# A change to a kernel

A Trainium2 kernel in raw Bass. Each change is traced through the code before it is run; then its result is given, and at the end why.

## The inputs

From the reference program:

~~~python
D_MODEL = 1024
BATCH = 1
SEQ = 256
DEPTH = 2
MEM_LEN = 256
HEAD_DIM = 64
SELF_WIDTH = 3 * D_MODEL // 4
N_MOBA_HEADS = SELF_WIDTH // HEAD_DIM
N_DIFF_HEADS = SELF_WIDTH // (2 * HEAD_DIM)
N_MEM_HEADS = 4
MEM_WIDTH = N_MEM_HEADS * HEAD_DIM
A_IN = 3 * SELF_WIDTH + MEM_WIDTH
B_IN = SELF_WIDTH + MEM_WIDTH
D_FF = 4 * D_MODEL
MOBA_BLOCK = 256
MOBA_TOPK = 3
Q_BLOCK = 128
MOBA_Q_CHUNK = 32
ROPE_THETA = 10000.0
EPS = 1e-6
NEG = -1e30
N_A_LAYERS = DEPTH // 2
N_B_LAYERS = DEPTH - N_A_LAYERS
DEPTH_2 = 1
CHUNK = 64
MIX_WIDTH = D_MODEL
A_WIDTH = MIX_WIDTH // 2
B_WIDTH = MIX_WIDTH - A_WIDTH
A_HEADS = A_WIDTH // HEAD_DIM
B_HEADS = B_WIDTH // HEAD_DIM
KV_LATENT = 128
IDX_HEADS = 4
IDX_DIM = 32
TOPK_MAX = 256
NUM_BUCKETS = 32
MAX_DISTANCE = 128
ROPE_BASE = 10000.0
RMS_EPS = 1e-6
GN_EPS = 1e-5
FFN_HIDDEN = ((-(-(8 * D_MODEL) // 3) + 255) // 256) * 256
IN_WIDTH = sum(IN_SIZES)
IN_OFFSETS = [int(o) for o in np.cumsum(IN_SIZES)[:-1]]
def setup_inputs(seed=0):
    out = dict(first_inputs(seed))
    for name, value in second_inputs(seed + 1).items():
        if name != "x":
            out[name + "_2"] = value
    return out
def setup_inputs(seed=0):
    import zlib
    import numpy as np
    out = dict(_drawn_inputs(seed))
    spreads = {}
    factors = {'a_lambda': 3.282,
     'a_mem_norm': 8.0,
     'kv_norm': 4.868,
     'b_norm_attn': 8.0,
     'b_mem_norm': 8.0,
     'q_norm_w_2': 8.0,
     'k_norm_w_2': 8.0,
     'kv_norm_w_2': 6.984,
     'rel_bias_2': 5.981,
     'ret_gn_w_2': 7.887,
     'ret_gn_b_2': 6.938,
     'norm2_w_2': 4.229}
    for name, (base, spread) in spreads.items():
        noise = np.random.default_rng([zlib.crc32(name.encode()), seed]).standard_normal(out[name].shape)
        drawn = base * np.exp(spread * noise) if base else spread * noise
        out[name] = __import__('jax').numpy.asarray(drawn.astype(out[name].dtype))
    for name, factor in factors.items():
        out[name] = (out[name] * factor).astype(out[name].dtype)
    return out
~~~

## The kernel

This version passes the check below. Parts that the changes do not touch are left out, as marked.

~~~python
from contextlib import ExitStack
import math
import numpy as np
import concourse.bass as bass
from concourse import mybir
F32 = mybir.dt.float32
F32R = mybir.dt.float32r
BF16 = mybir.dt.bfloat16
I32 = mybir.dt.int32
ACT = mybir.ActivationFunctionType
ALU = mybir.AluOpType
AX_X = mybir.AxisListType.X
P = 128
TOK = 256
NT = TOK // P
D = 1024
KT = D // P
DH = 64
COLS = 512
UK = 4
RING = 4
FRING = 3
AHEAD = 3
SELF = 768
DFF = 4096
CHUNKS = DFF // COLS
FFN = 2816
FCHUNK = 256
FCHUNKS = FFN // FCHUNK
# ... lines 30 to 44 left out
SMALL = 292
MOVES = {}
GAINS = ["a_mem_norm", "b_mem_norm", "a_norm_attn", "a_norm_mlp", "kv_norm", "b_norm_attn",
# ... lines 48 to 54 stand in the diff
    a = np.arange(half, dtype=np.float32)
    ten = np.float32(10000.0)
    out = {}
# ... lines 58 to 74 left out
def build(nc, A, out):
    UNITS = []
    def unit(w, rows, cols, nk=UK, gain=None):
# ... lines 78 to 83 left out
        else:
            at, parts = 0, []
# ... lines 86 to 89 left out
        un.n, un.nk, un.parts, un.gain = n, nk, parts, gain
        UNITS.append(un)
        return len(UNITS) - 1
    def chunk_units(w, cols, gain=None):
        return [unit(w, h * UK * P, cols, gain=None if gain is None else GAINS.index(gain) * KT + UK * h)
                for h in range(2)]
    STEPS = []
    count = Step()
    count.t, count.hi, count.chunk, count.s, count.o, count.resid = 0, 0, 0, 0, 0, 0
    count.rstd, count.rope, count.exp, count.relu2, count.osq, count.ss = 0, 0, 0, 0, 0, 0
    count.decayed, count.w, count.dots, count.rope_read = 0, 0, 0, 0
    count.up, count.inverse, count.sums = 0, 0, 0
    free = {}
    kinds = {}
    def add(kind):
        st = Step()
        kinds[kind] = kinds.get(kind, -1) + 1
        st.kind, st.name = kind, f"{kind} {kinds[kind]}"
        STEPS.append(st)
        return st
    def program(engine):
        steps = list(STEPS)
        at = {st.name: st for st in STEPS}
# ... lines 113 to 117 left out
    with ctx:
        def sb(name, shape, dt=F32):
            return ctx.enter_context(nc.sbuf_tensor(name, shape, dt))
        def sem(name):
            return ctx.enter_context(nc.semaphore(name))
# ... lines 123 to 127 left out
        set_hi, set_lo = ([s[:, :, part, :] for s in sets] for part in range(2))
        o_nat = sb("o_nat", [P, NT, D])
        zq = sb("zq", [P, 2, NT, COLS])
# ... lines 131 to 134 left out
        wT = sb("wT", [P, 2, COLS])
        memkv = sb("memkv", [P, 2, COLS])
        rope1 = sb("rope1_sb", [P, NT, 4 * 32])
        rope2 = sb("rope2_sb", [P, NT, 4 * 32])
        ident = sb("ident", [P, P])
# ... lines 140 to 147 left out
        selmask = sb("selmask", [P, NT, TOK], BF16)
        stat = sb("stat", [P, STATS])
        newton = sb("newton", [P, 2, 16])
        newton_dve = sb("newton_dve", [P, 2, 16])
        minus_half = sb("minus_half", [P, 16])
# ... lines 153 to 159 stand in the diff
        relu_dots = wT[:, :, :].rearrange("p a b -> p (a b)").rearrange("p (h n) -> p h n", h=4)
        score = [o_nat[:, 0, SMALL + 4:SMALL + 4 + P], e[:, 1, COLS - TOK:COLS]]
        work = wT[:, 1, COLS - TOK:COLS]
        btoep = [memkv[:, :, :].rearrange("p a b -> p (a b)").rearrange("p (h n) -> p h n", h=4),
                 set_lo[1][:, 0:4, :].bitcast(F32)]
        fgb = qk[:, 16:20, :].rearrange("p a b -> p (a b)")
        gn = zq[:, 0, :, :]
# ... lines 167 to 172 stand in the diff
        biasvec = e[0:8, 1, :]
        grow = [qk[0:len(group) * KT, 23 - i, 0:P] for i, group in enumerate((GAINS[:FIRST], GAINS[FIRST:]))]
        ncol = [0]
# ... lines 176 to 179 left out
        pb = lambda n: ctx.enter_context(nc.psum_tensor(n, [P, 2, COLS], F32))
        Pp, Tp, Sp, Op = pb("proj"), pb("turn"), pb("score"), pb("outp")
        Pb, Tb, Sb, Ob = ([pair[:, i, :] for i in range(2)] for pair in (Pp, Tp, Sp, Op))
# ... lines 183 to 192 left out
        mul_done = sem("mul_done")
        t_full = sem("t_full")
        t_hi = sem("t_hi")
        t_evac = [sem(f"t_evac{i}") for i in range(2)]
# ... lines 197 to 203 left out
        o_full = sem("o_full")
        osq_done = sem("osq_done")
        o_evac = sem("o_evac")
        resid_done = sem("resid_done")
        ss_done = sem("ss_done")
        rstd_done = sem("rstd_done")
        up_copied = sem("up_copied")
        up_added = sem("up_added")
# ... lines 212 to 218 stand in the diff
        sel_done = sem("sel_done")
        kava_done = sem("kava_done")
        ka_done = sem("ka_done")
# ... lines 222 to 249 left out
        def turned(n):
            return t_evac[n % 2], n // 2 + 1
        def t_use():
            n = count.t
            count.t += 1
            return n
        def turn_operand(src, half, gains, ready, set_free, cols=None):
            use = [t_use(), t_use()]
            for b in range(2):
                st = add("turn_operand")
                st.src, st.half, st.gains, st.ready, st.set_free = src, half, gains, ready, set_free
                st.b, st.use, st.hi = b, use, count.hi
            count.hi += 2
            return use
        split_next = [0]
        def split(u):
            while split_next[0] <= u:
                st = add("split")
                st.u = split_next[0]
                split_next[0] += 1
        def multiply(u, lhs, k0, use, bank, start, stop, hold=False, tiles=range(NT)):
            st = add("multiply")
            st.u, st.lhs, st.k0, st.use, st.bank, st.start = u, lhs, k0, use, bank, start
            st.stop, st.freed, st.tiles = stop, [free[bank, t] for t in range(NT)] if start else None, tiles
            if not hold:
                split(u + AHEAD)
        def multiply_around(action, *a):
            multiply(*a, hold=True, tiles=[0])
            done = action()
            multiply(*a, hold=True, tiles=[1])
            return done
        def half_around(action, us, h, lhs, use, bank="P"):
# ... lines 282 to 284 left out
        def evacuate(u, pieces, scale, slot_free=None, silu=False, bank="P"):
# ... lines 286 to 292 left out
        def rope_chunk(u, slot, table, scale, slot_free, bank="P"):
# ... lines 294 to 315 left out
        tok = lambda t: slice(t * P, (t + 1) * P)
        def pairs(a, first, n, scale=1.0):
# ... lines 318 to 336 left out
        ITEMS = []
# ... lines 338 to 378 left out
        def inverse_use(st, summed=True):
# ... lines 380 to 393 left out
        def statistics(src, ready, factor=None, kind="plain"):
            first, st = add("square_sum"), add("statistics")
            st.src, st.ready, st.n, st.ss, st.rs = src, ready, count.rstd, col(2), col(2)
            first.st = st
            st.what, st.factor = kind, factor
            if kind == "final":
                st.ss2, st.r2 = col(2), col(2)
            st.sums = count.ss + 1
            count.ss += 3 if kind == "final" else 2
            count.rstd += 2 if kind == "final" else 1
            st.n_done = count.rstd
            return st
        g_at = lambda name: GAINS.index(name) * KT
# ... lines 407 to 418 left out
        def mul_chunk_half(us, h, lhs, uses, bank="P", mixed=()):
# ... lines 420 to 467 left out
        multiply(v0[0], 0, 0, x1[0], "P", True, False, hold=True, tiles=[0])
# ... lines 469 to 471 left out
        multiply(v0[0], 0, 0, x1[0], "P", True, False, hold=True, tiles=[1])
# ... lines 473 to 486 left out
        r1 = rope_chunk(qk1[1], 1, rope1, rs_x, zfree[1])
# ... lines 488 to 500 left out
            multiply(memB[h], 1, UK * h, m1[h], "P", h == 0, h == 1, hold=True, tiles=[t])
# ... lines 502 to 553 left out
        (uses_a, r), mkB = finish_attention(A["a_w_out"][0], d[8:12], o8, memB[1], 1, g_at("a_norm_mlp"), vneed,
                                            memory_keys)
        zfree[1] = mkB + 1
        def mlp_units(w_up, w_down):
            base = len(UNITS)
            up = lambda j: [unit(w_up, h * UK * P, [(j * COLS, COLS)]) for h in range(2)]
            down = lambda j: [unit(w_down, j * COLS, [(c * COLS, COLS)]) for c in range(2)]
            up(0)
            for j in range(CHUNKS - 1):
                up(j + 1)
# ... lines 564 to 571 stand in the diff
                st.freed = [[free[b, t] for t in range(NT)] for b in "OS"]
            up_first(base, 0, [0], use0)
# ... lines 574 to 581 stand in the diff
            st.freed = [free["P", t] for t in range(NT)]
            st.w = (w_up, w_down)
            split_next[0] += 4 * (CHUNKS - 1)
            count.up += 2 * CHUNKS
            for t in range(NT):
                free["P", t] = (up_added, count.up - 1)
            return stt, base
        def mlp_end(base, gain, scale):
            ul = base + 4 * CHUNKS - 2
            mlp_step = STEPS[-1]
            uset, xset = mlp_step.uset, mlp_step.hset
# ... lines 593 to 599 left out
        sc, base = mlp(A["a_w_up"][0], A["a_w_down"][0], 0, uses_a, r, g_at("a_norm_mlp"))
        a0, r1, last = mlp_end(base, None, sc)
# ... lines 602 to 604 left out
        k0 = chunk_units(wkv, [(0, 512)], "kv_norm")
# ... lines 606 to 622 left out
        mul_chunk_half(k0, 1, 0, xb, mixed=(m[0], m[1]))
# ... lines 624 to 661 left out
        (uses_a, r), _ = finish_attention(A["b_w_out"][0], c[8:12], o8, last, 1, g_at("b_norm_mlp"), v_all,
                                          lambda: None)
        st = add("late_loads")
        st.o = count.o
        sc, base = mlp(A["b_w_up"][0], A["b_w_down"][0], 0, uses_a, r, g_at("b_norm_mlp"))
        a0, r1, last = mlp_end(base, g_at("norm1_w_2"), sc)
        w = A["w_in_2"][0]
        at = 512 + SMALL
# ... lines 670 to 685 left out
        small.chunk, small.ss, small.rs = ev.chunk, col(2), col(2)
# ... lines 687 to 728 left out
            multiply(us[h], 0, UK * h, use[h], "P", h == 0, h == 1, hold=True, tiles=[t])
# ... lines 730 to 733 left out
        kava.use, kava.s, kava.ss, kava.rs = sn_use, s_use((kava_done, 1)), col(2), col(2)
# ... lines 735 to 770 left out
        qn.chunk, qn.ss, qn.rs = ev.chunk, col(16), col(16)
        split(qa[1] + AHEAD)
        last = retention_out(3)
        group = add("group_center")
        group.o, group.mu, group.va, group.rs = last[1], col(16), col(16), col(16)
# ... lines 776 to 783 left out
        st = add("gain_load")
        st.free = zfree[0]
# ... lines 786 to 801 left out
        multiply(ua, 1, UK, o2, "P", True, False, hold=True, tiles=[0])
# ... lines 803 to 805 left out
        multiply(ua, 1, UK, o2, "P", True, False, hold=True, tiles=[1])
# ... lines 807 to 816 left out
        uses_a, r = out_tail(ub, (uc, 1, 0, o1), (ud, 1, 0, o1), 0, g_at("norm2_w_2"))
        fbase = len(UNITS)
        gate_up = lambda j: [unit_gate(j, h) for h in range(2)]
# ... lines 820 to 828 left out
        def unit_fdown(j):
            return unit(A["w_down_2"][0], j * FCHUNK, [(0, D)], nk=2)
        gate_up(0)
        for j in range(FCHUNKS - 1):
# ... lines 833 to 849 stand in the diff
        slot, prev, fills = [], [], []
        owner, filled = [None] * RING, [0] * RING
        for u in range(N_UNITS):
            s = u % RING if u < fbase else (fbase + (u - fbase) % FRING) % RING
# ... lines 854 to 871 left out
        def _(sp):
            def load(u):
# ... lines 874 to 877 left out
                for src, ks, cs in UNITS[u].parts:
                    sp.dma_start(dst[:, ks, cs], src).then_inc(landed[slot[u]], 16)
            def load_half(u, i):
                src, ks, cs = UNITS[u].parts[i]
# ... lines 882 to 913 left out
            def load_constants():
                load_gains(sp, 1)
                def spread(dst, src):
# ... lines 917 to 955 left out
            last = STEPS[-1]
# ... lines 957 to 962 left out
        def _(pool):
# ... lines 964 to 980 left out
            for st in program("POOL"):
# ... lines 982 to 1006 left out
                elif st.kind == "statistics":
# ... lines 1008 to 1012 left out
                    ins.then_inc(rstd_done, 1)
                    if st.what == "final":
                        pool.wait_ge(ss_done, st.sums + 2)
                        behind(inverse_rms(st.r2, st.ss2, D))
                        pool.tensor_tensor(st.rs, st.rs, st.r2, ALU.mult).then_inc(rstd_done, 1)
                elif st.kind == "diff_norm":
                    pool.wait_ge(osq_done, st.items[1].osq)
                    inverse_rms(st.ors, st.oss, P).then_inc(inverse_done, 1)
                elif st.kind == "small_norm":
# ... lines 1022 to 1027 stand in the diff
                    pool.wait_ge(gn_landed, 32)
                    behind(pool.tensor_tensor(y, y, gn[:, 0, :], ALU.mult))
                    behind(pool.tensor_tensor(y, y, gn[:, 1, :], ALU.add))
                    pool.wait_ge(*st.st.gate)
                    pool.tensor_tensor(y, y, zq[:, 1, 0, :], ALU.mult).then_inc(ob_done, 1)
        @block.scalar
        def _(act):
            def split_hi(u):
# ... lines 1036 to 1043 left out
                if prev[u] is not None:
                    act.wait_ge(mul_done, 2 * prev[u] + 2)
                hi_blocks(u, range(UNITS[u].nk)).then_inc(hi_done, 1)
            def hi_blocks(u, ks):
                g = UNITS[u].gain
                if g is None:
                    ks = slice(ks[0], ks[-1] + 1)
                    return act.activation(shaped(whi, u)[:, ks, :], shaped(raw, u)[:, ks, :], ACT.Copy)
                act.wait_ge(gain_cols, 1 if g < FIRST * KT else 3)
                for k in ks:
                    ins = act.activation(shaped(whi, u)[:, k, :], shaped(raw, u)[:, k, :], ACT.Copy,
                                         scale=gcol[:, g + k:g + k + 1])
                return ins
            def split_hi_loop(u, j, j0, per):
                act.wait_ge(landed[slot[u]], j * 32 + (32 * fills[u] - 32 * j0))
                act.wait_ge(mul_done, j * (2 * per) + (2 * prev[u] + 2 - 2 * per * j0))
                act.activation(shaped(whi, u), shaped(raw, u), ACT.Copy).then_inc(hi_done, 1)
            def mlp_chunk(st, j, peel, last=False):
                u0 = st.base + 2 + AHEAD + (4 * peel)
                one = (lambda u: split_hi(u)) if isinstance(j, int) else (lambda u: split_hi_loop(u, j, peel, 4))
                one(u0)
                if peel:
                    act.wait_ge(mul_done, j * 8 + (2 * st.base + 4))
# ... lines 1067 to 1073 left out
            def copy_crosses(multiplied, pairs):
                for q, pair in enumerate(pairs):
                    act.wait_ge(mul_done, multiplied + (q + 1))
                    act.activation(crosses[q], pair[:, :, TOK:2 * TOK], ACT.Copy).then_inc(up_copied, 1)
            def squares_hi(st, j, k0):
                for q in range(2):
# ... lines 1080 to 1104 stand in the diff
            load_gains(act, 0)
            act.wait_ge(consts_made, 1)
            act.activation(junk1[:], ident[:], ACT.Copy).then_inc(act_warm, 1)
            act.wait_ge(act_warm, 1)
            for st in program("ACT"):
# ... lines 1110 to 1130 left out
                elif st.kind == "turn_operand":
                    b = st.b
                    n = st.use[b]
                    act.wait_ge(t_full, n + 1)
                    if st.set_free and b == 0:
                        act.wait_ge(mul_done, st.set_free)
# ... lines 1137 to 1147 left out
                elif st.kind == "evacuate":
# ... lines 1149 to 1154 left out
                    for i, ((a, b), dst) in enumerate(st.pieces):
                        ins = act.activation(dst(t), banks[st.bank][t][:, a:b], ACT.Silu if st.silu else ACT.Copy,
                                             scale=st.scale.rs[:, t:t + 1])
# ... lines 1158 to 1175 left out
                elif st.kind == "exps":
# ... lines 1177 to 1180 left out
                    for c in range(2):
                        dst = e[:, it.buf, c * it.n:(c + 1) * it.n]
                        src = Sb[c][:, it.at:it.at + it.n] if it.kind == "mem" else dst
                        ins = act.activation(dst, src, ACT.Exp, bias=it.nm[:, c:c + 1],
                                             scale=1.0 if it.kind == "mem" else -1.0, accum_out=it.rs[:, c:c + 1])
# ... lines 1186 to 1217 left out
                elif st.kind == "retention_scores":
                    act.wait_ge(s_full, st.s + 2)
                    for a in range(2):
                        n = TOK - a * P
                        if st.p > 1:
                            act.wait_ge(o_full, ret_out[st.p - 2] + 1)
# ... lines 1224 to 1232 left out
                elif st.kind == "query_norm":
                    for t in range(NT):
                        act.wait_ge(chunk_evac, 2 * st.chunk + t + 1)
                        act.activation(query_sq[:, t, :], zq[:, 0, t, :], ACT.Square).then_inc(qsq_done, 1)
# ... lines 1237 to 1240 left out
                elif st.kind == "shared_kv":
                    s = st.s[0]
                    act.wait_ge(s_full, s + 1)
                    for t in range(NT):
                        act.activation(sn[:, t, 1, 0:DH], Sb[s % 2][:, t * P:t * P + DH], ACT.Copy)
                        ins = act.activation(v[:, t, 512:512 + DH], Sb[s % 2][:, t * P + DH:t * P + P], ACT.Copy)
                    ins.then_inc(kava_done, 1)
                elif st.kind == "mlp":
                    copy_crosses(2 * (st.base + 1), (Op, Sp))
                    mlp_chunk(st, 0, 0)
                    with act.Fori(1, CHUNKS - 2) as j:
# ... lines 1252 to 1264 stand in the diff
                if pair is not None:
                    pe.wait_ge(*pair)
            def wait_turned(n):
                wait(turned(n - 1))
                wait(turned(n))
            def products(out_, hi, lo, wh, wl, start, stop):
# ... lines 1271 to 1273 left out
            def half_unit(u, t, lhs, k0, out_, start, stop, ks=range(UK)):
                n = UNITS[u].n
                wh, wl = shaped(whi, u), shaped(wlo, u)
                for k in ks:
                    ins = products(out_[:, 0:n], set_hi[lhs][:, k0 + k, tok(t)], set_lo[lhs][:, k0 + k, tok(t)],
                                   wh[:, k, :], wl[:, k, :], start and k == 0, stop and k == UK - 1)
                if ks[-1] == UK - 1:
                    ins.then_inc(mul_done, 1)
# ... lines 1282 to 1293 left out
            def warm_up(n):
                for _ in range(n):
                    pe.transpose(Ob[1][:, 0:P], ident[:], ident[:])
            def turn_gains(group):
                n = (FIRST, len(GAINS) - FIRST)[group] * KT
                pe.wait_ge(gains_landed[group], 16 * (n // KT))
                if group:
                    pe.wait_ge(gain_cols, 1)
                pe.transpose(Sb[gain_s[group] % 2][:, 0:n], grow[group], ident[0:n, 0:n]).then_inc(s_full, 1)
            def turn_bank(n, src, tiles):
                for i, k in enumerate(tiles):
                    for t in range(NT):
# ... lines 1306 to 1313 stand in the diff
                    cols = slice((2 * q + i) * P, (2 * q + i + 1) * P)
                    for k in range(UK):
                        moving = sets[hset][:, UK * h + k, :, :].rearrange("p s n -> p (s n)")
                        pe.matmul(pair[:, i, :], wh[:, k, cols], moving, start=h == 0 and k == 0, stop=False)
                for i in range(2):
                    cols = slice((2 * q + i) * P, (2 * q + i + 1) * P)
                    for k in range(UK):
                        ins = pe.matmul(pair[:, i, 0:TOK], wl[:, k, cols], set_hi[hset][:, UK * h + k, :],
                                        start=False, stop=h == 1 and k == UK - 1)
                ins.then_inc(mul_done, 1)
            def mlp_chunk(st, j, peel, first):
                u0 = st.base + 2 + 4 * peel
                at = lambda base, per: j * per + (base - per * peel)
                for h in range(2):
                    u = u0 + h
                    pe.wait_ge(lo_done, at(u + 1, 4))
                    for q, pair in enumerate((Pp, Tp)):
                        if h == 0 and first and q == 0:
                            for t in range(NT):
                                wait(st.freed[t])
                        elif h == 0 and not first:
                            pe.wait_ge(up_added, j * 2 + (st.up0 + q + 1))
                        up_pair(u, h, q, st.hset, pair)
                pe.wait_ge(up_lo, j * 2 + (st.up0 + 2))
                for c, b in enumerate("SO"):
                    u = u0 + 2 + c
                    pe.wait_ge(lo_done, at(u + 1, 4))
                    if first:
# ... lines 1342 to 1356 stand in the diff
                                           set_lo[st.uset][:, k0 + k, tok(t)],
# ... lines 1358 to 1395 stand in the diff
                    pe.wait_ge(consts_landed, CONSTS)
                    pe.matmul(Sb[bias_s[0] % 2][0:8, :], rel8, onehot, start=True, stop=True).then_inc(s_full, 1)
                elif st.kind == "turn_operand":
                    n = st.use[st.b]
                    if st.b == 0:
                        wait(st.ready)
                    if n >= 2:
# ... lines 1403 to 1408 stand in the diff
                    else:
                        wait_turned(st.use)
                    if st.u == 0 and 0 in st.tiles:
                        first_half(st.lhs, banks[st.bank])
# ... lines 1413 to 1417 left out
                    for t in st.tiles:
# ... lines 1419 to 1421 left out
                        if st.start:
                            wait(st.freed[t])
                        half_unit(st.u, t, st.lhs, st.k0, banks[st.bank][t], st.start, st.stop)
                elif st.kind == "turn_heads":
# ... lines 1426 to 1428 left out
                    wait(turned(n - 2))
                    for i, b in enumerate(st.blocks):
                        ins = pe.transpose(Tb[n % 2][:, i * P:(i + 1) * P], st.src[:, t, b * P:(b + 1) * P], ident[:])
                    ins.then_inc(t_full, 1)
                elif st.kind == "scores":
                    wait_turned(max(it.need for it in st.items))
                    for c in range(2):
                        wait(st.s_free[c])
# ... lines 1437 to 1461 left out
                elif st.kind == "attend":
# ... lines 1463 to 1467 left out
                    O = Ob[it.o % 2]
# ... lines 1469 to 1506 left out
                elif st.kind == "shared_kv":
                    wait_turned(st.use)
                    s, freed = st.s
                    wait(freed)
# ... lines 1511 to 1514 left out
                elif st.kind == "retention_scores":
                    wait_turned(st.use)
                    for c in range(2):
                        wait(st.s_free[c])
# ... lines 1519 to 1524 left out
                elif st.kind == "retention_out":
                    pe.wait_ge(*st.need)
                    pe.wait_ge(masked, 2 * st.p + 2)
                    wait(st.o_free)
                    for t in range(NT):
                        for c in range(2):
                            h = 2 * st.p + c
                            for a in range(t + 1):
                                n = TOK - a * P
                                wt = ret[st.p % 2][a][:, c * n + (t - a) * P:c * n + (t - a + 1) * P]
# ... lines 1535 to 1546 stand in the diff
        @block.vector
        def _(dve):
            chain = [0]
            def behind(ins):
# ... lines 1551 to 1553 left out
            def split_lo(u, hi=None):
                if u >= N_UNITS:
                    return
                if u < HALVED:
                    for i, (made, done) in enumerate(((hi_half, lo_half), (hi_done, lo_done))):
                        dve.wait_ge(made, u + 1)
                        lo_blocks(u, range(2 * i, 2 * i + 2)).then_inc(done, 1)
                    return
                dve.wait_ge(hi_done, u + 1 if hi is None else hi)
                lo_blocks(u, range(UNITS[u].nk)).then_inc(lo_done, 1)
            def lo_blocks(u, ks):
                g = UNITS[u].gain
                if g is None:
                    ks = slice(ks[0], ks[-1] + 1)
# ... lines 1568 to 1587 left out
            def square_relu(st, j, pairs, before=None):
                for q, pair in enumerate(pairs):
                    if before is not None:
                        dve.wait_ge(up_lo, before * 2 + (st.up0 + q + 1))
                    dve.wait_ge(up_copied, j * 2 + (st.up0 + q + 1))
                    dve.tensor_tensor(squares[q], pair[:, :, 0:TOK], crosses[q], ALU.add).then_inc(up_added, 1)
                for q in range(2):
                    dve.wait_ge(up_added, j * 2 + (st.up0 + q + 1))
                    dve.scalar_tensor_tensor(out=squares[q], in0=squares[q], scalar=0.0, in1=squares[q],
                                             op0=ALU.max, op1=ALU.mult).then_inc(up_squared, 1)
            def squares_lo(st, j, k0):
                for q in range(2):
                    dve.wait_ge(up_hi, j * 2 + (st.up0 + q + 1))
# ... lines 1601 to 1618 stand in the diff
                split_lo(u0, hi(u0))
                squares_lo(st, j, UK)
                split_lo(u0 + 1, hi(u0 + 1))
                square_relu(st, j + 1, (Pp, Tp), j)
                split_lo(u0 + 2, hi(u0 + 2))
# ... lines 1624 to 1637 stand in the diff
                halves = lambda ap: ap.rearrange("p (h x d) -> p h x d", x=2, d=DH // 2)
                whole = lambda ap: ap.rearrange("p (h d) -> p h d", d=DH)
                dve.scalar_tensor_tensor(out=whole(t1), in0=whole(src), scalar=scale, in1=cos, op0=ALU.mult,
                                         op1=ALU.mult)
                for i in range(2):
                    sin = st.table[:, t, 64 + 32 * i:96 + 32 * i].unsqueeze(1).broadcast_to([P, nh, DH // 2])
                    last = dve.scalar_tensor_tensor(out=halves(t2)[:, :, i, :], in0=halves(src)[:, :, 1 - i, :],
                                                    scalar=scale, in1=sin, op0=ALU.mult, op1=ALU.mult)
                return last
            def rope_from_bank(st):
                t = st.t
                if t == 0:
                    dve.wait_ge(rstd_done, st.scale.n_done)
# ... lines 1651 to 1654 left out
                dve.wait_ge(mul_done, 2 * st.u + t + 1)
                if st.slot_free and t == 0:
                    dve.wait_ge(t_full, st.slot_free)
# ... lines 1658 to 1671 left out
            spread = lambda ap, n: ap.unsqueeze(2).broadcast_to([P, ap.shape[1], n])
            for st in program("DVE"):
# ... lines 1674 to 1865 left out
                elif st.kind == "retention_out":
# ... lines 1867 to 1869 left out
                    for t in range(NT):
                        at = 512 + st.p * P
# ... lines 1872 to 1875 left out
                elif st.kind == "group_center":
                    dve.wait_ge(o_evac, st.o)
                    for t in range(NT):
# ... lines 1879 to 1881 left out
                        dve.tensor_tensor(y, y, spread(mu, DH), ALU.subtract).then_inc(yc_done, 1)
# ... lines 1883 to 1889 left out
                elif st.kind == "group_scale":
                    group = st.st
                    for t in range(NT):
                        y = heads_view(o_nat[:, t, 512:1024])
                        dve.tensor_tensor(y, y, spread(group.rs[:, 8 * t:8 * t + 8], DH), ALU.mult).then_inc(yn_done, 1)
# ... lines 1895 to 1898 left out
                    behind(dve.tensor_tensor(y, y, gn[:, 0, :], ALU.mult))
                    behind(dve.tensor_tensor(y, y, gn[:, 1, :], ALU.add))
                elif st.kind == "group_gate":
# ... lines 1902 to 1914 stand in the diff
                        dve.wait_ge(mul_done, 2 * st.u + i + 1)
                        xs = x[:, t, c * COLS:(c + 1) * COLS]
                        dve.scalar_tensor_tensor(out=xs, in0=bank_of["SO"[c]][t][:], scalar=st.rs.rs[:, t:t + 1],
                                                 in1=xs, op0=ALU.mult, op1=ALU.add).then_inc(resid_done, 1)
# ... lines 1919 to 1930 left out
~~~

## The check

Each version is built for the chip and then run in the instruction-level simulator with its race detector on. The run must end, and the outputs must be finite and agree with the reference within bounds. A version can fail by a data race, a semaphore race, a deadlock, NaN or inf, wrong values, a read of memory that it has not written, or a refusal by the build. The simulator fills memory that was never written with NaN and refuses most reads of bytes that still belong to an earlier tile. The race detector takes semaphore waits and drains, with what follows from them, as order. Queue order serves between TensorE's matmuls and transposes, except in the row-tile case below; on another engine it does not order a compute instruction's write after an earlier compute instruction's read, whatever the distance. It also counts as data races, when nothing orders them, two engines on one PSUM bank and 32-partition quadrant, reads included; two matmuls from different row tiles of one tiling mode into one bank and quadrant; and two Pool instructions in which different Q7 cores both read or both write the same 16 partitions, the cores being counted from each operand's start partition. A wait on an engine's compute instruction covers its earlier compute instructions. Most reads of SBUF or PSUM bytes last written under another tensor's name are refused, padding included.

## Change 1, to the kernel above

~~~diff
--- before.py
+++ after.py
@@ -48,7 +48,7 @@
          "b_norm_mlp", "norm1_w_2", "final_norm", "norm2_w_2"]
 FIRST = 3
 HALVED = 2
-WARM = (30, 18)
+WARM = (17, 21)
 def shape_tables():
     half = DH // 2
     pos = np.arange(TOK, dtype=np.float32)[:, None]
@@ -153,7 +153,6 @@
         junk1 = sb("junk1", [P, P], BF16)
         mem_nat = o_nat
         rel8 = rt[0:32, 1, 0:8]
-        hidden = zq[:, 0, :, :]
         crosses, squares = ([zq[:, s, q, :].rearrange("p (b n) -> p b n", b=2) for q in range(2)] for s in range(2))
         zs = o_nat[:, 0, 0:2 * SMALL].rearrange("p (t n) -> p t n", t=2)
         sn = o_nat[:, 1, 0:768].rearrange("p (t b n) -> p t b n", t=2, b=3)
@@ -167,6 +166,9 @@
         ret = [[rt[:, 0, :], rt[:, 1, 0:TOK]], [e[:, 0, :], e[:, 1, 0:TOK]]]
         query_sq = zq[:, 1, :, :]
         junk = wT[:, :, :].rearrange("p a b -> p (a b)").bitcast(BF16).rearrange("p (t n) -> p t n", t=NT)
+        ones = wT[:, 0, 0:P]
+        diagonal = wT[:, 1, 0:TOK]
+        scale_row = memkv[:, 0, 0:TOK]
         lamrow = rt[:, 0, 0:256].rearrange("p (a b d) -> p a b d", a=2, b=2)
         lamprod = rt[:, 0, 256:384].rearrange("p (a d) -> p a d", a=2)
         onehot = e[0:32, 0, :]
@@ -212,7 +214,12 @@
         up_squared = sem("up_squared")
         up_hi = sem("up_hi")
         up_lo = sem("up_lo")
-        relu2_done = sem("relu2_done")
+        ones_made = sem("ones_made")
+        diagonal_made = sem("diagonal_made")
+        gate_scaled = sem("gate_scaled")
+        hidden_made = sem("hidden_made")
+        hidden_hi_done = sem("hidden_hi_done")
+        hidden_lo_done = sem("hidden_lo_done")
         silu_done = sem("silu_done")
         dots_done = sem("dots_done")
         dots_used = sem("dots_used")
@@ -564,8 +571,7 @@
                 down(j)
             down(CHUNKS - 1)
             return base
-        def mlp(w_up, w_down, hset, use0, r1, gain):
-            base = mlp_units(w_up, w_down)
+        def first_units(base, hset, use0, r1, gain, kind):
             def up_first(u, h, qs, use):
                 st = add("up_first")
                 st.u, st.h, st.qs, st.use, st.hset = u, h, qs, use, hset
@@ -574,8 +580,12 @@
             use1 = turn_operand(x, 1, [(gain, hset, UK)], (resid_done, r1.r + 2), 0)[-1]
             up_first(base, 0, [1], use0)
             split(base + AHEAD)
-            stt = statistics(x, (resid_done, r1.r + 2), kind="square")
+            stt = statistics(x, (resid_done, r1.r + 2), kind=kind)
             up_first(base + 1, 1, [0, 1], use1)
+            return stt
+        def mlp(w_up, w_down, hset, use0, r1, gain):
+            base = mlp_units(w_up, w_down)
+            stt = first_units(base, hset, use0, r1, gain, "square")
             split(base + 1 + AHEAD)
             st = add("mlp")
             st.base, st.hset, st.uset, st.up0 = base, hset, 1 - hset, count.up
@@ -833,17 +843,13 @@
             gate_up(j + 1)
             unit_fdown(j)
         unit_fdown(FCHUNKS - 1)
-        use1 = multiply_around(lambda: turn_operand(x, 1, [(g_at("norm2_w_2"), 0, UK)], (resid_done, r.r + 2), 0)[-1],
-                               fbase, 0, 0, uses_a, "O", True, False)
-        split(fbase + AHEAD)
-        rs_f = statistics(x, (resid_done, r.r + 2))
-        multiply(fbase + 1, 0, UK, use1, "O", False, True)
-        for t in range(NT):
-            free["O", t] = (relu2_done, count.relu2 + t + 1)
+        rs_f = first_units(fbase, 0, uses_a, r, g_at("norm2_w_2"), "plain")
+        split(fbase + 1 + AHEAD)
+        st = add("spread_scale")
+        st.rs, st.use = rs_f, t_use()
         st = add("ffn")
-        st.base, st.uset, st.hset, st.t0, st.hi0 = fbase, 1, 0, count.t, count.hi
-        st.relu0, st.rs = count.relu2, rs_f
-        st.freed = {b: [free[b, t] for t in range(NT)] for b in "PSO"}
+        st.base, st.uset, st.hset, st.up0, st.spread = fbase, 1, 0, count.up, STEPS[-2].use
+        st.freed = [free["P", t] for t in range(NT)]
         st = add("store")
         st.u, st.rs, st.r = len(UNITS) - 1, rs_f, count.resid
         N_UNITS = len(UNITS)
@@ -1022,6 +1028,9 @@
                     inverse_of_sums(st, st.rs, st.ss, P)
                 elif st.kind == "shared_key_sum":
                     inverse_of_sums(st.st, st.st.rs, st.st.ss, DH)
+                elif st.kind == "spread_scale":
+                    pool.wait_ge(o_full, count.o)
+                    pool.memset(ones, 1.0).then_inc(ones_made, 1)
                 elif st.kind == "group_gate":
                     y = o_nat[:, 0, 512:1024]
                     pool.wait_ge(yn_done, 1)
@@ -1080,25 +1089,25 @@
                     act.wait_ge(up_squared, j * 2 + (st.up0 + q + 1))
                     act.activation(set_hi[st.uset][:, k0 + 2 * q:k0 + 2 * q + 2, :], squares[q], ACT.Copy)\
                        .then_inc(up_hi, 1)
-            def ffn_chunk(st, j, peel):
+            def ffn_chunk(st, j, peel, last=False):
                 u0 = st.base + 2 + AHEAD + 3 * peel
                 one = (lambda u: split_hi(u)) if isinstance(j, int) else (lambda u: split_hi_loop(u, j, peel, 3))
                 one(u0)
-                hidden_hi(st, j, 0, 1)
+                if peel:
+                    act.wait_ge(mul_done, j * 6 + (2 * st.base + 4))
+                hidden_hi(st, j, 0)
                 one(u0 + 1)
-                silu(st, j * 6 + (2 * st.base + 6))
+                copy_crosses(j * 6 + (2 * st.base + 6), (Pp, Tp))
                 one(u0 + 2)
-            def hidden_hi(st, j, k0, per):
-                for b in range(2):
-                    act.wait_ge(t_full, j * 2 + (st.t0 + b + 1))
-                    k = k0 + per * b
-                    act.activation(set_hi[st.uset][:, k:k + per, :], Tb[(st.t0 + b) % 2][:, 0:per * TOK], ACT.Copy)\
-                       .then_inc(t_hi, 1)
-            def silu(st, multiplied, bank=Pb):
-                for t in range(NT):
-                    act.wait_ge(mul_done, multiplied + (t + 1))
-                    act.activation(zq[:, 1, t, 0:FCHUNK], bank[t][:, 0:FCHUNK], ACT.Silu, scale=st.rs.rs[:, t:t + 1])\
-                       .then_inc(silu_done, 1)
+                silu(st, j + 1)
+                if last:
+                    hidden_hi(st, j + 1, 2)
+            def silu(st, j):
+                act.wait_ge(gate_scaled, j + 1)
+                act.activation(squares[0], squares[0], ACT.Silu).then_inc(silu_done, 1)
+            def hidden_hi(st, j, k0):
+                act.wait_ge(hidden_made, j + 1)
+                act.activation(set_hi[st.uset][:, k0:k0 + 2, :], squares[1], ACT.Copy).then_inc(hidden_hi_done, 1)
             def biases(h):
                 return bass.AP(bias_rows.tensor, h * P * 512 + P - 1, [[511, P], [P * 512, 4], [1, TOK]])
             banks = {"P": Pb, "S": Sb, "O": Ob}
@@ -1252,13 +1261,12 @@
                         mlp_chunk(st, j, 1)
                     mlp_chunk(st, CHUNKS - 2, CHUNKS - 2, last=True)
                 elif st.kind == "ffn":
-                    act.wait_ge(rstd_done, st.rs.n_done)
-                    silu(st, 2 * (st.base + 1), Ob)
+                    copy_crosses(2 * (st.base + 1), (Op, Sp))
+                    silu(st, 0)
                     ffn_chunk(st, 0, 0)
                     with act.Fori(1, FCHUNKS - 2) as j:
                         ffn_chunk(st, j, 1)
-                    ffn_chunk(st, FCHUNKS - 2, FCHUNKS - 2)
-                    hidden_hi(st, FCHUNKS - 1, 2, 1)
+                    ffn_chunk(st, FCHUNKS - 2, FCHUNKS - 2, last=True)
         @block.tensor
         def _(pe):
             def wait(pair):
@@ -1306,8 +1314,6 @@
                         at = (i * NT + t) * P
                         ins = pe.transpose(Tb[n % 2][:, at:at + P], src(t, k), ident[:])
                 ins.then_inc(t_full, 1)
-            def hidden_block(t, k):
-                return hidden[:, t, k * P:(k + 1) * P]
             def up_pair(u, h, q, hset, pair):
                 wh, wl = shaped(whi, u), shaped(wlo, u)
                 for i in range(2):
@@ -1342,15 +1348,12 @@
                         pe.wait_ge(up_added, st.up0 + 2 - c)
                     for t in range(NT):
                         half_unit(u, t, st.uset, UK, banks[b][t], first, False)
-            def hidden_operand(st, j):
-                for n in range(st.t0, st.t0 + 2):
-                    pe.wait_ge(t_evac[n % 2], j + (n // 2 + 1))
-            def ffn_down(st, u, k0, first, last, between=None):
+            def ffn_down(st, u, k0, first, last):
                 wh, wl = shaped(whi, u), shaped(wlo, u)
                 for c, b in enumerate("SO"):
                     for t in range(NT):
                         if first:
-                            wait(st.freed[b][t])
+                            pe.wait_ge(up_added, st.up0 + 2 - c)
                         for k in range(2):
                             cs = slice(c * COLS, (c + 1) * COLS)
                             ins = products(banks[b][t][:], set_hi[st.uset][:, k0 + k, tok(t)],
@@ -1358,38 +1361,28 @@
                                            wh[:, k, cs], wl[:, k, cs], first and k == 0, last and k == 1)
                         if last or c == 1:
                             ins.then_inc(mul_done, 1)
-                    if between and c == 0:
-                        between()
-            def ffn_turns(st, j):
-                pe.wait_ge(relu2_done, j * 2 + (st.relu0 + 2))
-                for b in range(2):
-                    n = st.t0 + b
-                    pe.wait_ge(t_evac[n % 2], j + n // 2)
-                    turn_bank(st.t0 + b, hidden_block, [b])
-            def ffn_chunk(st, j, peel, first, between=None):
+            def ffn_chunk(st, j, peel, first):
                 u0 = st.base + 2 + 3 * peel
                 at = lambda base, per: j * per + (base - per * peel)
                 for h in range(2):
                     u = u0 + h
                     pe.wait_ge(lo_done, at(u + 1, 3))
-                    for t in range(NT):
-                        if h == 0 and first:
-                            wait(st.freed["P"][t])
+                    for q, pair in enumerate((Pp, Tp)):
+                        if h == 0 and first and q == 0:
+                            for t in range(NT):
+                                wait(st.freed[t])
+                        elif h == 0 and first:
+                            wait(turned(st.spread))
                         elif h == 0:
-                            pe.wait_ge(relu2_done, at(st.relu0 + 2 * peel + t + 1, 2))
-                        half_unit(u, t, st.hset, UK * h, Pb[t], h == 0, h == 1)
-                    if h == 0:
-                        ffn_turns(st, j)
-                hidden_operand(st, j)
+                            pe.wait_ge(up_added, j * 2 + (st.up0 + q + 1))
+                        up_pair(u, h, q, st.hset, pair)
+                pe.wait_ge(hidden_lo_done, j + 1)
                 pe.wait_ge(lo_done, at(u0 + 3, 3))
-                ffn_down(st, u0 + 2, 0, first, False, between)
+                ffn_down(st, u0 + 2, 0, first, False)
             for st in program("PE"):
                 if st.kind == "setup":
                     pe.wait_ge(consts_made, 1)
                     warm_up(WARM[0])
-                elif st.kind == "first_gains":
-                    turn_gains(0)
-                    warm_up(WARM[1])
                 elif st.kind == "constants":
                     pe.wait_ge(consts_made, 3)
                     turn_gains(1)
@@ -1403,6 +1396,9 @@
                         wait(turned(n - 2))
                     k0 = UK * st.half + 2 * st.b
                     turn_bank(n, lambda t, k: st.src[:, t, k * P:(k + 1) * P], [k0, k0 + 1])
+                    if n == 1:
+                        turn_gains(0)
+                        warm_up(WARM[1])
                 elif st.kind == "multiply":
                     if isinstance(st.use, tuple):
                         wait(st.use)
@@ -1535,12 +1531,18 @@
                                 dst = Ob[st.o % 2][:, t * P + c * DH:t * P + (c + 1) * DH]
                                 ins = pe.matmul(dst, wt, v[:, a, h * DH:(h + 1) * DH], start=a == 0, stop=a == t)
                     ins.then_inc(o_full, 1)
+                elif st.kind == "spread_scale":
+                    n = st.use
+                    pe.wait_ge(ones_made, 1)
+                    pe.wait_ge(diagonal_made, NT)
+                    wait(turned(n - 2))
+                    pe.matmul(Tb[n % 2][:, 0:TOK], ones, diagonal, start=True, stop=True).then_inc(t_full, 1)
                 elif st.kind == "ffn":
                     ffn_chunk(st, 0, 0, True)
                     with pe.Fori(1, FCHUNKS - 2) as j:
                         ffn_chunk(st, j, 1, False)
-                    ffn_chunk(st, FCHUNKS - 2, FCHUNKS - 2, False, lambda: ffn_turns(st, FCHUNKS - 1))
-                    wait_turned(st.t0 + 2 * FCHUNKS - 1)
+                    ffn_chunk(st, FCHUNKS - 2, FCHUNKS - 2, False)
+                    pe.wait_ge(hidden_lo_done, FCHUNKS)
                     u = st.base + 3 * FCHUNKS - 1
                     pe.wait_ge(lo_done, u + 1)
                     ffn_down(st, u, 2, False, True)
@@ -1601,18 +1603,24 @@
                     ks = slice(k0 + 2 * q, k0 + 2 * q + 2)
                     dve.tensor_tensor(set_lo[st.uset][:, ks, :], squares[q], set_hi[st.uset][:, ks, :],
                                       ALU.subtract).then_inc(up_lo, 1)
-            def gated(st, j, bank=Pb):
-                for t in range(NT):
-                    dve.wait_ge(silu_done, j * 2 + (t + 1))
-                    dve.tensor_tensor(hidden[:, t, 0:FCHUNK], zq[:, 1, t, 0:FCHUNK], bank[t][:, FCHUNK:2 * FCHUNK],
-                                      ALU.mult).then_inc(relu2_done, 1)
-            def hidden_lo(st, j, k0, per):
-                for b in range(2):
-                    dve.wait_ge(t_hi, j * 2 + (st.hi0 + b + 1))
-                    ks = slice(k0 + per * b, k0 + per * b + per)
-                    dve.tensor_tensor(set_lo[st.uset][:, ks, :], Tb[(st.t0 + b) % 2][:, 0:per * TOK]
-                                      .rearrange("p (k n) -> p k n", k=per), set_hi[st.uset][:, ks, :],
-                                      ALU.subtract).then_inc(t_evac[(st.t0 + b) % 2], 1)
+            def gate_up(st, j, pairs, before=None):
+                if before is not None:
+                    dve.wait_ge(hidden_lo_done, before + 1)
+                dve.wait_ge(up_copied, j * 2 + (st.up0 + 1))
+                dve.tensor_tensor(squares[0], pairs[0][:, :, 0:TOK], crosses[0], ALU.add).then_inc(up_added, 1)
+                dve.wait_ge(up_added, j * 2 + (st.up0 + 1))
+                row = scale_row.unsqueeze(1).broadcast_to([P, 2, TOK])
+                dve.tensor_tensor(squares[0], squares[0], row, ALU.mult).then_inc(gate_scaled, 1)
+                dve.wait_ge(up_copied, j * 2 + (st.up0 + 2))
+                dve.tensor_tensor(squares[1], pairs[1][:, :, 0:TOK], crosses[1], ALU.add).then_inc(up_added, 1)
+            def gated(st, j):
+                dve.wait_ge(up_added, j * 2 + (st.up0 + 2))
+                dve.wait_ge(silu_done, j + 1)
+                dve.tensor_tensor(squares[1], squares[1], squares[0], ALU.mult).then_inc(hidden_made, 1)
+            def hidden_lo(st, j, k0):
+                dve.wait_ge(hidden_hi_done, j + 1)
+                dve.tensor_tensor(set_lo[st.uset][:, k0:k0 + 2, :], squares[1], set_hi[st.uset][:, k0:k0 + 2, :],
+                                  ALU.subtract).then_inc(hidden_lo_done, 1)
             def mlp_chunk(st, j, peel, last=False):
                 u0 = st.base + 2 + AHEAD + 4 * peel
                 hi = lambda u: j * 4 + (u + 1 - 4 * peel)
@@ -1624,14 +1632,17 @@
                 if last:
                     squares_lo(st, j + 1, 0)
                 split_lo(u0 + 3, hi(u0 + 3))
-            def ffn_chunk(st, j, peel):
+            def ffn_chunk(st, j, peel, last=False):
                 u0 = st.base + 2 + AHEAD + 3 * peel
                 hi = lambda u: j * 3 + (u + 1 - 3 * peel)
                 split_lo(u0, hi(u0))
-                hidden_lo(st, j, 0, 1)
+                hidden_lo(st, j, 0)
                 split_lo(u0 + 1, hi(u0 + 1))
+                gate_up(st, j + 1, (Pp, Tp), j)
+                split_lo(u0 + 2, hi(u0 + 2))
                 gated(st, j + 1)
-                split_lo(u0 + 2, hi(u0 + 2))
+                if last:
+                    hidden_lo(st, j + 1, 2)
             bank_of = {"P": Pb, "S": Sb, "O": Ob}
             def turn_pairs(st, t, nh, src, scale, t1, t2):
                 cos = st.table[:, t, 0:64].unsqueeze(1).broadcast_to([P, nh, DH])
@@ -1902,13 +1913,23 @@
                     y = o_nat[:, 1, 512:1024]
                     dve.wait_ge(*st.st.gate)
                     dve.tensor_tensor(y, y, zq[:, 1, 1, :], ALU.mult).then_inc(ob_done, 1)
+                elif st.kind == "spread_scale":
+                    n = st.use
+                    dve.wait_ge(rstd_done, st.rs.n_done)
+                    dve.wait_ge(o_full, count.o)
+                    for t in range(NT):
+                        dve.tensor_scalar(diagonal[:, tok(t)], ident[:], st.rs.rs[:, t:t + 1], None, ALU.mult)\
+                           .then_inc(diagonal_made, 1)
+                    dve.wait_ge(t_full, n + 1)
+                    dve.tensor_copy(scale_row, Tb[n % 2][:, 0:TOK]).then_inc(t_evac[n % 2], 1)
+                    dve.wait_ge(t_evac[n % 2], n // 2 + 1)
                 elif st.kind == "ffn":
-                    gated(st, 0, Ob)
+                    gate_up(st, 0, (Op, Sp))
+                    gated(st, 0)
                     ffn_chunk(st, 0, 0)
                     with dve.Fori(1, FCHUNKS - 2) as j:
                         ffn_chunk(st, j, 1)
-                    ffn_chunk(st, FCHUNKS - 2, FCHUNKS - 2)
-                    hidden_lo(st, FCHUNKS - 1, 2, 1)
+                    ffn_chunk(st, FCHUNKS - 2, FCHUNKS - 2, last=True)
                 elif st.kind == "store":
                     dve.wait_ge(rstd_done, st.rs.n_done)
                     for i, (c, t) in enumerate((c, t) for c in range(2) for t in range(NT)):
~~~

### Trace

1. The diff, hunk by hunk.
 - `WARM` goes from (30, 18) to (17, 21).
 - `hidden` goes; `ones` = wT row 0, 0:128, `diagonal` = wT row 1, 0:256, `scale_row` = memkv row 0, 0:256.
 - `relu2_done` goes; six semaphores arrive.
 - `first_units` is cut out of `mlp`; the FFN uses it with kind "plain".
 - A `spread_scale` step takes one Tb use; `ffn` carries `up0`, `spread` and `freed` for P.
 - Pool: memset of `ones`.
 - ACT: cross copies, silu in place, `hidden_hi`.
 - PE: `up_pair` replaces `half_unit`, no hidden transposes, ones-by-diagonal matmul; `turn_gains(0)` moves behind the turn with n == 1.
 - DVE: `gate_up`, `gated`, `hidden_lo`, diagonal and row copy.

2. Startup. Can moving `turn_gains(0)` form a cycle? Uses 0 and 1 skip `wait(turned(n - 2))` since n < 2, so PE reaches the gains transpose without an evacuation. It waits only for `gains_landed[0]`, fed by ACT's `load_gains(act, 0)` before ACT's step loop. Consumers of the gain columns wait on a semaphore. Warm-up transposes write Ob[1] from PE alone. That the first two Tb uses are `turn_operand` steps lies in omitted lines; the printed first multiply uses `x1[0]`. No cycle in the printed code.

3. `first_units`. With base = fbase: `up_first(base,0,[0])`, turn of half 1, `up_first(base,0,[1])`, split to base+3, statistics, `up_first(base+1,1,[0,1])`, then split to base+4. `up_pair` increments `mul_done` once, so the two units give 2base+1 to 2base+4. `copy_crosses(2 * (st.base + 1), ...)` waits 2base+3 and 2base+4, the second half of each pair. Counts agree.

4. Semantics. A gate unit has 512 columns, gate 0:256 and up 256:512, as the removed `silu` and `gated` read them. `up_pair` with q=0 takes 0:256 into the first pair and q=1 takes 256:512 into the second. Hidden features are on partitions and tokens on the free axis, so the per-token scale must be a row. ones.T @ diagonal gives out[m, t*128+i] = rs[i, t] in every partition. Only the gate is scaled before Silu; up stays unscaled until `store` multiplies by `st.rs.rs`, as before. Block i of `squares[1]` is feature block i, matching k of `unit_fdown`. Values are right.

5. `spread_scale` memory. Does `ones` overlap live data? `junk` covers all of wT in bf16, and may be the statistics' discard target. DVE waits `rstd_done` for this statistic, hence for the sums. Pool runs its statistics branch earlier in program order; its wait on `ss_done` is in omitted lines, but the "final" branch's extra wait at `st.sums + 2` fits a preceding wait for the two tile sums. PE attention reads of wT are covered by `o_full` at `count.o`. `scale_row` reuses the bias table in memkv; the same DVE wait precedes the write. The tensors keep their names, and every byte of `ones` and both halves of `diagonal` are written before `ones_made` 1 and `diagonal_made` 2 let PE read.

6. Tb use n. The matmul writes Tb[n%2], 256 fp32 columns, within one bank. PE waits `turned(n - 2)`; DVE copies after `t_full` n+1, increments `t_evac`, and waits for its own increment before `scale_row` is read. This closes the same-engine read-after-write that the Trainium skill's VectorE page warns of. Then Tp is written in both banks by chunk 0's q=1. One bank is covered by `wait(turned(st.spread))`; the other held use n-1, the second turn of half 1, whose product in `up_first(base+1)` needs it evacuated. By the pattern of `multiply`, that step waits both turns; its PE body is omitted. `first_units` passes exactly that use.

7. Operands. The memset is SBUF on Pool. `tensor_scalar` takes fp32 ident and a [P,1] scalar. Each DVE add has one PSUM and one SBUF input, keeping the Trainium skill's PSUM limit of one PSUM tensor input. `scale_row` broadcast is [P,2,256], like `squares[0]`. All legal.

8. Base counts. `count.up` adds 16 per mlp, so up0 = 32, matching 16 increments each of `up_copied` and `up_added`. `silu_done` started from zero in the removed waits, so j+1 is right.

9. First trip. ACT copies Op then Sp crosses. DVE adds to `squares[0]` (`up_added` 33), waits 33, scales (`gate_scaled` 1), and adds the second (34). ACT runs silu. `gated` waits 34 and `silu_done` 1, then raises `hidden_made` 1. PE's first down waits 34 for S and 33 for O: S was pairs[1], O pairs[0]. Correct.

10. Could chunk 0 overwrite crosses before DVE read them, as PE does not wait `up_added` in the first up part? ACT has run `silu(st, 0)` (after `gate_scaled`) and `hidden_hi(st, 0, 0)` (after `hidden_made` 1, itself after `up_added` 34). Both cross reads are complete before `copy_crosses`. Closed.

11. Middle trip j=4. PE: units base+14, base+15 up into Pp/Tp after `up_added` 41 and 42, which `gate_up` for chunk 4 produced; then unit base+16 down after `hidden_lo_done` 5. ACT: split base+17, then `mul_done` ≥ 24+2base+4, which is the completion of chunk 3's down (2base+4+6·4). So set 1 blocks 0:2 are free for `hidden_hi`; `hidden_lo` follows through `hidden_hi_done`. Cross copies wait 2base+31 and 2base+32, the base+15 products. Correct.

12. `squares` reuse. `gate_up(5)` writes after `hidden_lo_done` 5. That increment follows `hidden_hi_done` 5, which follows `hidden_made` 5, so the reads of both squares by `gated(4)`, ACT and `hidden_lo(4)` are finished. The in-place silu sits between `gate_scaled` and `silu_done`. Crosses are read under `up_copied`, and PE overwrites pairs only after `up_added`; ACT and DVE never share a bank at once.

13. Cycle test at j. ACT split base+5+3j needs PE's base+2+3j, which needs `up_added` of j, issued by DVE in trip j-1 before `split_lo(u0 + 2)`. ACT's third split needs the down of j, needing `hidden_lo_done` j+1, which DVE issues before `gate_up`. ACT silu(j+1) needs `gate_scaled`, issued before DVE waits for the third split. No cycle. Chunk 0's unit base+2 needs `turned(spread)`, reached by DVE before `ffn`.

14. Last trip j=9: `hidden_hi(10, 2)` and `hidden_lo(10, 2)` write blocks 2:4, last read before `mul_done` 2base+4. PE waits `hidden_lo_done` 11 and unit base+32, makes four increments, and `store` waits 2(base+32)+1 to +4. `STEPS[-2]` is the spread step once `ffn` is added.

15. Weighing. No fault follows from the printed lines. The riskiest new access is Pool's memset of `ones` over bytes that `junk` covers, closed by `pool.wait_ge(o_full, count.o)` together with the preceding statistics wait. The next is Tp's reuse for products, closed by `wait(turned(st.spread))`. The forecast is a pass, with residual risk in omitted branches.

Verdict before the run: it passes the check (chance of passing: 84 in 100).

### Result

The version passed the check.

## Why change 1 passed

A near version deadlocked:

~~~text
DeadlockException: Deadlock detected!
simulate(): machine quiescent with 9 timeline(s) still parked — deadlock:
  The program has branches, so an instruction said to be still to come may never run.
  Core 0: DVE is stuck at I-7291 (TensorTensor, kernel.py:1569): hi_done (Sem111) is 144 and must be >= 145. Everything found on this core that adds to it has run; ACT I-1921 (Activation, kernel.py:1059) is the last in program order.
  Core 0: SP is stuck at I-512 (DMACopy, kernel.py:964): resid_done (Sem128) is 20 and must be >= 21. DVE I-7308 (TensorScalarPtr, kernel.py:1937) would add 1, but comes 10 instructions after I-7291, where DVE is stuck; 3 more instructions would add to it.
[cut]
~~~

From that version to this one:

~~~diff
--- before.py
+++ after.py
@@ -845,4 +845,5 @@
         unit_fdown(FCHUNKS - 1)
         rs_f = first_units(fbase, 0, uses_a, r, g_at("norm2_w_2"), "plain")
+        split(fbase + 1 + AHEAD)
         st = add("spread_scale")
         st.rs, st.use = rs_f, t_use()
~~~

The split schedule at the seam between `first_units` and the `ffn` loop could most easily have broken. `first_units` contains only `split(base + AHEAD)`, which reaches unit fbase+3. The loop on ACT and DVE starts at `u0 = st.base + 2 + AHEAD`, unit fbase+5. Unit fbase+4, the down unit of chunk 0, is split only by `split(fbase + 1 + AHEAD)`.

The near version lacks that line, so ACT raises `hi_done` once too few. DVE's waits in the loop are absolute, `hi = lambda u: j * 3 + (u + 1 - 3 * peel)`. ACT's later splits cover the deficit until none is left. At the last trip j=9, u0 is fbase+32, the last unit, and the wait asks for fbase+33. The message shows 144 against 145, with every adder already run. This fits fbase = 112, likely, since some units are in omitted code. DVE's `store` follows that wait, so SP's missing `resid_done` is a consequence.

With the line, the splits run 0 to fbase+4, then fbase+5 to fbase+32: one increment per unit, and the last wait is met. The deciding rule comes from the code's counts and the message: a wait on a semaphore whose increments each add 1 needs as many increments as its absolute value.

On a chip. No chip run of this version is shown, and a pass in the simulator leaves that open.

The trace in hindsight. The forecast was right. Step 3 records the split to base+4, and step 13 starts the loop's splits at base+5; together they close the seam, but the trace never joins them or names a skipped unit as the danger. Recounted: 6 `mul_done` per chunk, 2base+64 before the last down unit, and `up_added` 41 and 42 at j=4 all agree. Step 15 ranks `ones` over `junk` and the reuse of Tp highest instead. Step 5 guessed Pool's `ss_done` wait, step 6 the body of `up_first`, and step 2 the first turns; step 8 read the removed waits from the diff. The pass settles those doubts for the simulator only.

To carry over. When a helper is cut out of a software-pipelined prologue, list the units it splits ahead and the first unit the loop splits, and check that they meet with no gap, because absolute semaphore counts can hide a missing unit until the last wait.
